# A change to a kernel

A Trainium2 kernel in raw Bass. Each change is traced through the code before it is run; then its result is given, and at the end why.

## The inputs

From the reference program:

~~~python
D_MODEL = 1024
BATCH = 1
SEQ = 1024
DEPTH = 1
DEC_BATCH = 8
DEC_SEQ = 1
PAST_LEN = 2048
PAGE_SIZE = 128
MIX_W = D_MODEL
ATTN_W = MIX_W // 2
POOL_W = MIX_W - ATTN_W
HEAD_DIM = 64
N_HEADS = ATTN_W // (2 * HEAD_DIM)
V_DIM = 2 * HEAD_DIM
IN_COLS = 3 * ATTN_W + POOL_W
POOL_WINDOWS = (2, 4, 8, 16)
N_POOL_GROUPS = len(POOL_WINDOWS)
POOL_GW = POOL_W // N_POOL_GROUPS
POOL_BUF = max(POOL_WINDOWS) - 1
ROPE_THETA = 10000.0
Q_BLOCK = 128
N_EXPERTS = 64
TOP_K = 8
N_EXPERT_GROUPS = 8
TOPK_GROUPS = 4
EXPERT_DIM = 256
SHARED_DIM = 256
ROUTED_SCALE = 2.5
MOE_BLOCK = 128
EPS = 1e-6
kernel_name = "hybrid_diffattn_pool_moe_step"
~~~

The reference program's inputs, by name, type and shape:

~~~text
x_prompt: float32 [1, 1024, 1024]
x_sample: float32 [8, 1, 1024]
c_prompt: float32 [1, 1024]
c_sample: float32 [8, 1024]
cache_k: float32 [1, 160, 128, 4, 128]
cache_v: float32 [1, 160, 128, 4, 128]
state_pool: float32 [1, 8, 15, 512]
page_table: int32 [8, 16]
ada_w: float32 [1, 1024, 6144]
ada_b: float32 [1, 6144]
pre_mix_g: float32 [1, 1024]
post_mix_g: float32 [1, 1024]
pre_ffn_g: float32 [1, 1024]
post_ffn_g: float32 [1, 1024]
w_in: float32 [1, 1024, 2048]
w_out: float32 [1, 1024, 1024]
lambda_q1: float32 [1, 64]
lambda_k1: float32 [1, 64]
lambda_q2: float32 [1, 64]
lambda_k2: float32 [1, 64]
subln_g: float32 [1, 128]
pool_w: float32 [1, 4, 128, 128]
pool_scale: float32 [1, 512]
router_w: float32 [1, 1024, 64]
router_bias: float32 [1, 64]
expert_w_gate: float32 [1, 64, 1024, 256]
expert_w_up: float32 [1, 64, 1024, 256]
expert_w_down: float32 [1, 64, 256, 1024]
shared_w_gate: float32 [1, 1024, 256]
shared_w_up: float32 [1, 1024, 256]
shared_w_down: float32 [1, 256, 1024]
~~~

## The kernel

This version passes the check below. Parts that the changes do not touch are left out, as marked.

~~~python
import math
from contextlib import ExitStack, contextmanager
import numpy as np
import concourse.bass as bass
from concourse import mybir
F32 = mybir.dt.float32
I32 = mybir.dt.int32
U32 = mybir.dt.uint32
ALU = mybir.AluOpType
ACT = mybir.ActivationFunctionType
AX_X = mybir.AxisListType.X
RED = bass.bass_isa.ReduceOp
P = 128
D = 1024
KC = D // P
SEQ = 1024
NT = SEQ // P
# ... lines 18 to 20 left out
NPG = PAST // PAGE
# ... lines 22 to 29 left out
NE = 64
TOPK = 8
EG = 8
# ... lines 33 to 38 left out
NTOK = SEQ + NS
NBLK = NTOK * TOPK // P + NE
NBLK += NBLK % 2
# ... lines 42 to 45 left out
def constants():
# ... lines 47 to 57 left out
    put("before", (r[:, None] < r[None, :]).astype(np.float32))
    put("ones", np.ones((P, P)))
# ... lines 60 to 66 left out
    first, later, prev, samp = [], [], [], []
# ... lines 68 to 81 left out
    put("iota_e", np.tile(np.arange(NE), (P, 1)))
    put("lower_g", np.tile((np.arange(EG)[None, :] < np.arange(EG)[:, None]).reshape(1, -1), (P, 1)))
    put("steps_128", np.tile(P * np.arange(1, 9), (P, 1)))
    put("steps_3", np.tile(SLOTS * np.arange(1, NE // SLOTS + 1), (P, 1)))
    put("block_id", r[:, None])
# ... lines 87 to 90 left out
    ids = np.stack([SEQ + r] + [t * P + r for t in range(NT)], 1)
    return np.concatenate([ids, np.full((P, TOK_STRIDE), NTOK)], 1).astype(np.int32)
class Step:
    def __init__(self, n, par, turn):
        self.n, self.par, self.turn = n, par, turn
    @property
    def next(self):
        return Step(self.n + 1, 1 - self.par, self.turn + self.par)
def fixed(n):
    return Step(n, n % 2, n // 2)
def wait(eng, sem, value):
    if not isinstance(value, int) or value > 0:
        eng.wait_ge(sem, value)
def addressed(eng, *aps):
    for ap in aps:
        if not isinstance(ap.offset, int):
            eng.lower_val(ap.offset * 4)
    return aps
class Own:
    def __init__(self, eng, sem):
        self.eng, self.sem, self.base, self.n = eng, sem, 0, 0
    def __call__(self, ins):
        ins.then_inc(self.sem, 1)
        self.n += 1
        return ins
# ... lines 116 to 127 stand in the diff
     pre_mix_g, post_mix_g, pre_ffn_g, post_ffn_g, w_in, w_out, lq1, lk1, lq2, lk2, subln_g, pool_w,
     pool_scale, router_w, router_bias, ew_gate, ew_up, ew_down, sw_gate, sw_up, sw_down, const_d, consti_d) = ins
    y_prompt, y_sample, k_prompt, v_prompt, pool_prompt, k_sample, v_sample, pool_sample = outs
    _, at = constants()
    ctx = ExitStack()
    with ctx:
        ctx.enter_context(nc.allow_non_contiguous_dma(reason="small tables"))
        base = nc.sbuf_base + (-nc.sbuf_base) % 64
        def place(name, kb, shape, dt=F32):
            return nc.alloc_sbuf_tensor_at(name, shape, dt, offset=base + int(kb * 1024))
        used = []
        def sem(name, keep=False):
            s = nc.alloc_semaphore(name)
            if not keep:
                used.append(s)
            return s
        def free_semaphores():
            nc.clear_and_free_semaphores(used)
            nc.all_engine_barrier()
            used.clear()
        def dram(name, shape, dt=F32):
            return nc.dram_tensor(name, shape, dt, kind="Internal").ap()
        ps = ctx.enter_context(nc.psum_tensor("ps", [P, 8, 512], F32))
        mod_d = dram("mod_d", (NS + 1, MODS * D))
        q_samp_d = dram("q_samp_d", (NS, AW))
# ... lines 153 to 156 left out
        h2_d = dram("h2_d", (NTOK + 1, D))
# ... lines 158 to 160 left out
        rows_d = dram("rows_d", (NBLK * P, D))
# ... lines 162 to 164 left out
        tbl = place("tbl", 14.75, [1, 512], I32)
# ... lines 166 to 169 left out
        def c(name, rows=P):
            a, b = at[name]
            return const[0:rows, a:b]
# ... lines 173 to 193 left out
        with nc.Block() as block:
            @block.sync
            def _(sp):
# ... lines 197 to 208 left out
                sp.dma_start(tbl[:, 0:NS * NPG], page_table.rearrange("a b -> (a b)").rearrange(
# ... lines 210 to 249 left out
            def _(dve):
# ... lines 251 to 277 left out
                dve.sem_inc(mods_made, 1)
# ... lines 279 to 320 left out
        with nc.Block() as block:
            @block.sync
            def _(sp):
# ... lines 324 to 330 left out
                def load_keys(s):
                    seq = s.n - 1
                    query, = addressed(sp, q_samp_d[bass.ds(seq, 1), :].rearrange("o d -> (o d)").partition_broadcast(P))
                    sp.wait_ge(prod_made, NPG * s.n)
                    sp.dma_start(qbc[s.par][:, :], query).then_inc(q_in[s.par], 16)
                    for g in range(NPG):
                        page = sp.value_load(tbl[0:1, bass.ds(seq * NPG + g, 1)], min_val=0, max_val=cache_k.shape[1] - 1)
                        keys, = addressed(sp, ck[bass.ds(page, 1)].rearrange("o p d -> p (o d)"))
                        sp.wait_ge(prod_made, NPG * seq + g - 3 + 2 * NPG)
# ... lines 340 to 352 left out
                sp.sem_inc(qT_out, 16)
# ... lines 354 to 377 left out
                with sp.Fori(0, 3) as it:
# ... lines 379 to 394 left out
            def _(pool):
# ... lines 396 to 403 left out
                pool.sem_inc(prod_made, 2 * NPG)
                products(fixed(1))
                with pool.Fori(0, 3) as it:
# ... lines 407 to 410 left out
            def _(act):
# ... lines 412 to 438 left out
                act.sem_inc(qkT_here, 1)
# ... lines 440 to 452 left out
                with act.Fori(0, 3) as it:
# ... lines 454 to 458 left out
            def _(pe):
# ... lines 460 to 466 left out
                def project(s, rows):
                    pe.wait_ge(hT_here, s.n + 1)
                    for bank, col, done, free in ((4, 3 * AW, z_proj, z_here), (5, 2 * AW, v_proj, v_here),
# ... lines 470 to 474 left out
                        if done is not None:
                            m.then_inc(done, 1)
# ... lines 477 to 502 left out
                pe.sem_inc(qk_tr, 1)
# ... lines 504 to 523 left out
                with pe.Fori(0, 3) as it:
# ... lines 525 to 529 left out
            def _(dve):
# ... lines 531 to 555 left out
                def rope(s, rows):
# ... lines 557 to 567 left out
                    dve.sem_inc(rope_read, 1)
# ... lines 569 to 572 left out
                    dve.sem_inc(qk_ready, 1)
# ... lines 574 to 586 left out
                dve.sem_inc(qs_ready, 1)
# ... lines 588 to 600 left out
                with own.loop(3, 14) as it:
# ... lines 602 to 633 left out
        w_made, wt_tr, wt_here, pv_done, o_here, o_sq = (
            sem("w_made"), sem("wt_tr"), sem("wt_here"), sem("pv_done"), sem("o_here"), sem("o_sq"))
        ms2, rt2, o_scaled, oT_tr, mixh_here, mixh_out = (
            sem("ms2"), sem("rt2"), sem("o_scaled"), sem("oT_tr"), sem("mixh_here"), sem("mixh_out"))
# ... lines 638 to 642 left out
        with nc.Block() as block:
            @block.sync
            def _(sp):
                sp.dma_start(w_out_sb[:, :, :], w_out[0].rearrange("(c p) n -> p c n", p=P)).then_inc(w_out_here, 16)
                sp.wait_ge(zeroed, 3)
                with sp.Fori(0, NH) as hd:
                    top, low = addressed(sp, qT_d[bass.ds(hd, 1), 0:HD, :].rearrange("o p t -> p (o t)"),
                                         qT_d[bass.ds(hd, 1), HD:P, :].rearrange("o p t -> p (o t)"))
                    sp.wait_ge(qz_free, hd + CR_QZ)
                    sp.dma_start(qz[0][0:HD, :], top).then_inc(qz_in, 16)
                    sp.dma_start(qz[1][HD:P, :], low).then_inc(qz_in, 16)
                    for j in range(2):
                        row, = addressed(sp, v_samp_d[bass.ds(2 * hd + j, 1), :])
                        sp.wait_ge(dec_mm, 2 * hd + j - 1 + CR_DECM)
                        sp.dma_start(vnew[j][:, :], row).then_inc(vn_in[j], 16)
                    for q in range(2 * NPG):
                        page = sp.value_load(tbl[0:1, bass.ds(hd * (2 * NPG) + q, 1)], min_val=0, max_val=cache_v.shape[1] - 1)
                        vals, = addressed(sp, cv[bass.ds(page, 1)].rearrange("o p d -> p (o d)"))
                        sp.wait_ge(v_used, hd * (2 * NPG) + q - 7 + CR_V)
                        sp.dma_start(vring[q % 8][:, :], vals).then_inc(v_in[q % 8], 16)
                sp.wait_ge(mixs_here, 1)
                sp.dma_start(mix_d[0, :, 0:NH, 0:NS], mixs[:, :, :]).then_inc(mixs_out, 16)
                sp.wait_ge(mixs_out, 16)
            @block.gpsimd
            def _(pool):
                pool.wait_ge(dmax, 1)
                pool.partition_all_reduce(dm[:, 1, :], dm[:, 0, :], P, RED.max).then_inc(gmax, 1)
                pool.wait_ge(dsum, 1)
                pool.partition_all_reduce(dm[:, 3, :], dm[:, 2, :], P, RED.add).then_inc(gsum, 1)
            @block.scalar
            def _(act):
                act.sem_inc(exp_done[0], CR_EXP)
                act.sem_inc(exp_done[1], CR_EXP)
                act.sem_inc(wt_here, CR_WT)
                act.sem_inc(dec_here, CR_DEC)
                act.sem_inc(mixh_here, CR_MIX)
                act.sem_inc(mixh_out, 16)
# ... lines 680 to 686 stand in the diff
                    def turned(i):
                        s = hd * NT + i
                        act.wait_ge(wt_tr, s + 1 + CR_WTT)
                        act.wait_ge(pv_done, s - 1 + CR_PV)
                        act.activation(wtsT[i % 2][:, 0:i + 1, :], ps[:, 4:6, :].rearrange("p b (k t) -> p (b k) t", t=P)[:, 0:i + 1],
# ... lines 692 to 703 stand in the diff
                            act.activation(exps[i % 2][m][:, 0:(i + 1) * P],
                                           ps[:, 2 * m:2 * m + 2, :].rearrange("p b t -> p (b t)")[:, 0:(i + 1) * P], ACT.Exp,
                                           bias=s2[i % 2][:, m:m + 1], accum_out=s2[i % 2][:, 2 + m:3 + m]).then_inc(exp_done[m], 1)
                        if i >= 1:
                            turned(i - 1)
                        if i >= 2:
                            square(i - 2)
                    turned(NT - 1)
                    square(NT - 2)
# ... lines 713 to 719 stand in the diff
                    act.activation(mixh[:, :, :], ps[:, 4:6, :].rearrange("p b (k t) -> p (b k) t", t=P), ACT.Copy,
                                   scale=subln[:, 0:1]).then_inc(mixh_here, 1)
                    act.wait_ge(mixh_here, hd + 1 + CR_MIX)
                    act.dma_start(mix_to, mixh[:, :, :]).then_inc(mixh_out, 16)
                act.wait_ge(od_ms, 1)
                act.activation(sd[:, 2:3], sd[:, 1:2], ACT.Sqrt).then_inc(od_rt, 1)
                act.wait_ge(mixh_out, 16 * NH + 16)
            @block.tensor
            def _(pe):
                pe.sem_inc(wt_tr, CR_WTT)
                pe.sem_inc(pv_done, CR_PV)
# ... lines 731 to 737 stand in the diff
                    def scores(i):
                        s = hd * NT + i
                        if i == 0:
                            pe.wait_ge(qz_in, 32 * hd + 32)
                        for m in range(2):
                            pe.wait_ge(exp_done[m], s + CR_EXP)
                            for b in range(i // 4 + 1):
                                n = min(512, (i + 1) * P - 512 * b)
                                last = pe.matmul(ps[:, 2 * m + b, 0:n], qz[m][:, i * P:(i + 1) * P],
                                                 kT[:, bass.ds(hd, 1), 512 * b:512 * b + n].rearrange("p o t -> p (o t)"),
                                                 start=True, stop=True)
                            c0 = (i % 4) * P
                            last = pe.matmul(ps[:, 2 * m + i // 4, c0:c0 + P], ident, c("causal"), start=False, stop=True,
                                             skip_group_check=True)
                            last.then_inc(s_done[m], 1)
                        if i == NT - 1:
                            pe.wait_ge(s_done[1], hd * NT + NT)
                            pe.sem_inc(qz_free, 1)
                    def values(i):
                        for j in range(4):
                            q = 4 * i + j
                            seq, g = 2 * hd + q // NPG, q % NPG
                            if g == 0:
                                pe.wait_ge(dec_here, seq + CR_DEC)
                                pe.matmul(ps[:, 7, 0:NH], zero[:, :], zero[:, 0:NH], start=True, stop=True)
                            pe.wait_ge(v_in[q % 8], 64 * hd + 16 * (q // 8 + 1))
                            for h in range(NH):
                                last = pe.matmul(ps[:, 7, h:h + 1], vring[q % 8][:, h * P:(h + 1) * P],
                                                 wV[:, bass.ds(seq, 1), g, h:h + 1].rearrange("p o h -> p (o h)"),
                                                 start=False, stop=True, skip_group_check=True)
                            last.then_inc(v_used, 1)
                            if g == NPG - 1:
                                pe.wait_ge(vn_in[q // NPG], 16 * hd + 16)
                                for h in range(NH):
                                    last = pe.matmul(ps[:, 7, h:h + 1], vnew[q // NPG][:, h * P:(h + 1) * P],
                                                     wV[0:1, bass.ds(seq, 1), NPG, h:h + 1].rearrange("p o h -> p (o h)"),
                                                     start=False, stop=True, skip_group_check=True)
                                last.then_inc(dec_mm, 1)
                    def turn(i):
                        s = hd * NT + i
                        pe.wait_ge(w_made, s + 1 + CR_W)
                        pe.wait_ge(wt_here, s + CR_WT)
                        if i == 0:
                            pe.wait_ge(mixh_here, hd + CR_MIX)
# ... lines 782 to 784 left out
                    def product(i):
                        s = hd * NT + i
                        pe.wait_ge(wt_here, s + 1 + CR_WT)
                        pe.wait_ge(o_here, s + CR_O)
                        for j in range(i + 1):
                            last = pe.matmul(ps[:, 6, 0:P], wtsT[i % 2][:, j, :], v_all[:, j, bass.ds(hd * P, P)],
# ... lines 791 to 800 left out
                    pe.wait_ge(o_scaled, hd + 1)
                    for i in range(NT):
                        last = pe.transpose(ps[:, 4 + i // 4, (i % 4) * P:(i % 4 + 1) * P], o_h[:, i, :], ident)
                    last.then_inc(oT_tr, 1)
# ... lines 805 to 809 left out
            def _(dve):
                own = Own(dve, dve2)
                dve.sem_inc(w_made, CR_W)
                dve.sem_inc(o_here, CR_O)
# ... lines 814 to 837 left out
                with own.loop(NH, 8 * 3 + 1) as hd:
                    def maxima(i):
                        s = hd * NT + i
# ... lines 841 to 845 left out
                    def combine(i):
                        s = hd * NT + i
# ... lines 848 to 859 left out
                    def o_copy(i):
                        dve.wait_ge(pv_done, hd * NT + i + 1 + CR_PV)
# ... lines 862 to 871 left out
                    dve.wait_ge(o_sq, hd * NT + NT)
                    dve.tensor_scalar(so[:, 8:16], so[:, 0:8], 1.0 / P, EPS, ALU.mult, ALU.add).then_inc(ms2, 1)
                    dve.wait_ge(rt2, hd + 1)
# ... lines 875 to 878 left out
                    dve.wait_ge(oT_tr, hd + 1)
# ... lines 880 to 901 left out
        rw = place("rw", 85, [P, KC, NE])
        msamp = place("msamp", 87, [NS, 3, D])
        lg = place("lg", 99, [P, T9, NE])
        sig = place("sig", 101.5, [P, T9, NE])
        sel = place("sel", 104, [P, T9, NE])
        mask = place("mask", 106.5, [P, T9, NE])
        pairs = place("pairs", 109, [P, T9 * EG, 28])
        cmp_a = place("cmp_a", 117, [P, T9 * EG, EG])
        cmp_b = place("cmp_b", 119.5, [P, T9 * EG, EG])
        onehot = place("onehot", 122, [P, T9 * TOPK, NE])
        picked = place("picked", 140, [P, T9 * TOPK, NE])
# ... lines 913 to 922 left out
        first_b = place("first_b", 200, [P, NE])
        first_r = place("first_r", 200.25, [P, NE])
        rbias = place("rbias", 200.5, [P, NE])
        bt = place("bt", 200.75, [P, 8])
        bt_i = place("bt_i", 200.8125, [P, 4], I32)
        nbT = place("nbT", 201, [NE, P])
        tots = place("tots", 109, [P, T9, NE])
        cntc = place("cntc", 112, [NE, P, 8])
# ... lines 931 to 945 left out
        sig_here, mask_made, rank_mm, nbT_made, first_mm, addr_made, bt_made, bt_out, tok_out = (
            sem("sig_here"), sem("mask_made"), sem("rank_mm"), sem("nbT_made"), sem("first_mm"), sem("addr_made"),
# ... lines 948 to 951 left out
        with nc.Block() as block:
            @block.sync
            def _(sp):
# ... lines 955 to 963 left out
                def stores(s):
                    a, rows = tokens(s)
                    x1_to, h2_to = x1_d[bass.ds(a, rows), :], h2_d[bass.ds(a, rows), :]
# ... lines 967 to 974 left out
                for j in range(2):
                    sp.sem_inc(x1_out[j], 16)
                    sp.sem_inc(h2_out[j], 16)
                    sp.sem_inc(h2T_out[j], 16)
# ... lines 979 to 984 left out
                sp.dma_start(h2_d[NTOK:NTOK + 1, :].rearrange("o (a b) -> (o a) b", a=2),
                             zrow[:, :]).then_inc(z_out, 16)
                stores(fixed(0))
                with sp.Fori(0, 3) as it:
# ... lines 989 to 1001 left out
                sp.dma_start(tbl[:, :], blk_d.rearrange("(o b) c -> o (b c)", o=1)).then_inc(bt_in, 16)
                sp.wait_ge(bt_in, 16)
            @block.gpsimd
            def _(pool):
                pool.wait_ge(addr_made, 1)
                for t in range(T9):
                    rows = NS if t == 0 else P
                    for k in range(TOPK):
                        pool.indirect_dma_start(
                            out=tok_d[:, :], out_offset=bass.IndirectOffsetOnAxis(ap=addr[0:rows, t * TOPK + k:t * TOPK + k + 1], axis=0),
                            in_=consti[0:rows, t:t + 1], in_offset=None).then_inc(tok_out, 16)
                pool.wait_ge(tok_out, 16 * T9 * TOPK)
            @block.scalar
            def _(act):
                def body(s, rows):
# ... lines 1017 to 1029 left out
                    act.activation(lg[0:rows, bass.ds(s.n, 1), :].rearrange("p o e -> p (o e)"), ps[0:rows, 6, 0:NE],
# ... lines 1031 to 1033 left out
                with act.Fori(0, NT // 2) as it:
# ... lines 1035 to 1039 left out
            def _(pe):
# ... lines 1041 to 1048 left out
                def route(s, rows):
# ... lines 1050 to 1053 left out
                                            c("ident", rows)[:, 0:rows])
                    last.then_inc(h2_tr, 1)
                    pe.wait_ge(h2T_here, s.n + 1)
                    wait(pe, lg_here, s.n)
                    for k in range(KC):
                        last = pe.matmul(ps[0:rows, 6, 0:NE], h2T[s.par][:, k, 0:rows], rw[:, k, :], start=(k == 0), stop=(k == KC - 1))
                    last.then_inc(r_mm, 1)
                pe.wait_ge(w_out_here, 16)
                pe.wait_ge(rw_in, 16)
                out(fixed(0), NS)
                out(fixed(1), P)
                route(fixed(0), NS)
                with pe.Fori(0, 3) as it:
                    for s in (Step(2 * it + 1, 1, it), Step(2 * it + 2, 0, it + 1)):
                        out(s.next, P)
                        route(s, P)
                out(fixed(8), P)
                route(fixed(7), P)
                route(fixed(8), P)
                pe.wait_ge(mask_made, 1)
                for t in range(T9):
                    dst = ps[:, 0, t * NE:(t + 1) * NE] if t < NT else ps[:, 1, 0:NE]
                    pe.matmul(dst, c("before"), mask[:, t, :], start=True, stop=(t == 0))
                    for u in range(t):
                        pe.matmul(dst, c("ones"), mask[:, u, :], start=False, stop=(u == t - 1))
                for t in range(T9):
# ... lines 1080 to 1086 stand in the diff
                def body(s, rows, g1, b2, a2):
                    m = ps[0:rows, 2 * s.par:2 * s.par + 2, :].rearrange("p b n -> p (b n)")
                    x1, t = x1b[s.par][0:rows, :], t3[0:rows, :]
                    dve.wait_ge(ss_here, s.n + 1)
                    dve.tensor_scalar(s3[0:rows, 1:2], s3[0:rows, 0:1], 1.0 / D, EPS, ALU.mult, ALU.add).then_inc(ms_a, 1)
                    dve.wait_ge(rt_a, s.n + 1)
                    own(dve.reciprocal(s3[0:rows, 3:4], s3[0:rows, 2:3]))
                    own.wait()
                    wait(dve, h2_made, s.n)
                    dve.scalar_tensor_tensor(out=t, in0=m, scalar=s3[0:rows, 3:4], in1=g1, op0=ALU.mult, op1=ALU.mult
                                             ).then_inc(t_made, 1)
                    dve.wait_ge(t_made, s.n + 1)
                    dve.wait_ge(xr_in[s.par], 16 * s.turn + 16)
                    dve.wait_ge(x1_out[s.par], 16 * s.turn + 16)
                    dve.tensor_tensor(x1, t, xr[s.par][0:rows, :], ALU.add).then_inc(x1_made, 1)
                    dve.wait_ge(x1_made, s.n + 1)
                    own(dve.scalar_tensor_tensor(out=t, in0=x1, scalar=1.0, in1=x1, op0=ALU.mult, op1=ALU.mult,
                                                 accum_out=s3[0:rows, 4:5]))
                    own.wait()
                    dve.tensor_scalar(s3[0:rows, 5:6], s3[0:rows, 4:5], 1.0 / D, EPS, ALU.mult, ALU.add).then_inc(ms_b, 1)
                    dve.wait_ge(rt_b, s.n + 1)
                    own(dve.reciprocal(s3[0:rows, 7:8], s3[0:rows, 6:7]))
                    own.wait()
                    own(dve.scalar_tensor_tensor(out=t, in0=x1, scalar=s3[0:rows, 7:8], in1=a2, op0=ALU.mult, op1=ALU.mult))
                    own.wait()
                    dve.wait_ge(h2_out[s.par], 16 * s.turn + 16)
# ... lines 1113 to 1121 left out
                with own.loop(NT // 2, 8) as it:
                    for s in (Step(2 * it + 1, 1, it), Step(2 * it + 2, 0, it + 1)):
                        body(s, P, mods[:, G1, :], mods[:, B2, :], mods[:, A2, :])
                def do(ins):
                    own(ins)
                    own.wait()
                dve.wait_ge(rb_in, 16)
                dve.wait_ge(sig_here, 1)
                do(dve.tensor_tensor(sel[:, :, :], sig[:, :, :], rbias[:, :].unsqueeze(1).to_broadcast([P, T9, NE]), ALU.add))
                selg = sel.rearrange("p t (g e) -> p (t g) e", g=EG)
                at_pair = 0
                for d in range(1, EG):
                    own(dve.tensor_tensor(pairs[:, :, at_pair:at_pair + EG - d], selg[:, :, 0:EG - d], selg[:, :, d:EG], ALU.add))
                    at_pair += EG - d
                own.wait()
                do(dve.tensor_reduce(gsc[:, :], pairs[:, :, :], AX_X, ALU.max))
# ... lines 1138 to 1141 left out
                own(dve.tensor_tensor(ca, other, this, ALU.is_gt))
                do(dve.tensor_tensor(cb, other, this, ALU.is_equal))
                do(dve.tensor_tensor(cmp_b.rearrange("p a h -> p (a h)").rearrange("p (t q) -> p t q", t=T9),
                                     cmp_b.rearrange("p a h -> p (a h)").rearrange("p (t q) -> p t q", t=T9),
                                     c("lower_g").unsqueeze(1).to_broadcast([P, T9, EG * EG]), ALU.mult))
                do(dve.tensor_tensor(cmp_a[:, :, :], cmp_a[:, :, :], cmp_b[:, :, :], ALU.add))
                do(dve.tensor_reduce(grank[:, :], cmp_a[:, :, :], AX_X, ALU.add))
                do(dve.tensor_scalar(grank[:, :], grank[:, :], float(TOPG) - 0.5, NEG, ALU.is_gt, ALU.mult))
                do(dve.tensor_tensor(selg, selg, grank[:, :].unsqueeze(2).to_broadcast([P, T9 * EG, EG]), ALU.add))
# ... lines 1151 to 1156 left out
                do(dve.tensor_copy(top_f[:, :], top_i.rearrange("p t k -> p (t k)")))
                do(dve.tensor_tensor(onehot[:, :, :], top_f[:, :].unsqueeze(2).to_broadcast([P, T9 * TOPK, NE]),
                                     c("iota_e").unsqueeze(1).to_broadcast([P, T9 * TOPK, NE]), ALU.is_equal))
                oh = onehot.rearrange("p (t k) e -> p t k e", k=TOPK)
                do(dve.tensor_reduce(mask[:, :, :], onehot.rearrange("p (t k) e -> p t e k", k=TOPK), AX_X, ALU.add))
                dve.tensor_scalar(mask[:, 0, :], mask[:, 0, :], c("is_sample"), None, ALU.mult).then_inc(mask_made, 1)
                pk = picked.rearrange("p (t k) e -> p t k e", k=TOPK)
                do(dve.tensor_tensor(pk, oh, sig[:, :, :].unsqueeze(2).to_broadcast([P, T9, TOPK, NE]), ALU.mult))
                do(dve.tensor_reduce(wraw.rearrange("p t k -> p (t k)"), picked[:, :, :], AX_X, ALU.add))
                do(dve.tensor_reduce(wsum[:, 0, :], wraw[:, :, :], AX_X, ALU.add))
                do(dve.reciprocal(wsum[:, 1, :], wsum[:, 0, :]))
                do(dve.scalar_tensor_tensor(out=route_w[:, :, :], in0=wraw[:, :, :], scalar=SCALE_ROUTED,
                                            in1=wsum[:, 1, :].unsqueeze(2).to_broadcast([P, T9, TOPK]), op0=ALU.mult, op1=ALU.mult))
                dve.wait_ge(rank_mm, 1)
                do(dve.tensor_tensor(cntc[:, :, :], ps[0:NE, 3, 0:P].unsqueeze(2).to_broadcast([NE, P, 8]),
                                     c("steps_128", NE).unsqueeze(1).to_broadcast([NE, P, 8]), ALU.is_gt))
                do(dve.tensor_reduce(nbT[:, :], cntc[:, :, :], AX_X, ALU.add))
                dve.tensor_scalar(nbT[:, :], nbT[:, :], 1.0, None, ALU.add).then_inc(nbT_made, 1)
                dve.wait_ge(first_mm, 1)
                own(dve.tensor_copy(first_b[:, :], ps[:, 4, 0:NE]))
                do(dve.tensor_scalar(first_r[:, :], ps[:, 4, 0:NE], float(P), None, ALU.mult))
                do(dve.tensor_tensor(tots[:, :, :], ps[:, 0:2, :].rearrange("p b n -> p (b n)")[:, 0:T9 * NE].rearrange(
                    "p (t e) -> p t e", e=NE), first_r[:, :].unsqueeze(1).to_broadcast([P, T9, NE]), ALU.add))
                do(dve.tensor_tensor(pk, oh, tots[:, :, :].unsqueeze(2).to_broadcast([P, T9, TOPK, NE]), ALU.mult))
                do(dve.tensor_reduce(dst_f[:, :], picked[:, :, :], AX_X, ALU.add))
                do(dve.tensor_copy(dst_i[:, :], dst_f[:, :]))
                own(dve.tensor_scalar(addr[:, :], dst_i[:, :], P - 1, 8, ALU.bitwise_and, ALU.logical_shift_left))
                do(dve.tensor_scalar(dst_t[:, :], dst_i[:, :], 7, None, ALU.logical_shift_right))
                dve.tensor_tensor(addr[:, :], addr[:, :], dst_t[:, :], ALU.bitwise_or).then_inc(addr_made, 1)
                own(dve.tensor_scalar(sel[:, 0, :], first_b[:, :], c("block_id"), None, ALU.is_le))
                do(dve.tensor_scalar(sel[:, 1, :], first_b[:, :], c("block_id"), None, ALU.is_equal))
                own(dve.tensor_reduce(bt[:, 4:5], sel[:, 0, :], AX_X, ALU.add))
                do(dve.tensor_reduce(bt[:, 2:3], sel[:, 1, :], AX_X, ALU.add))
# ... lines 1190 to 1196 stand in the diff
        free_semaphores()
        w_gu = place("w_gu", 41, [P, SLOTS, 2, KC * F])
        w_dn = place("w_dn", 89, [P, SLOTS, FC * D])
        xg = [place(f"xg{j}", 113 + 4 * j, [P, D]) for j in range(2)]
        xT = [place(f"xT{j}", 121 + 4 * j, [P, KC, P]) for j in range(2)]
        sg = [place(f"sg{j}", 129 + j, [P, F]) for j in range(2)]
        hb = [place(f"hb{j}", 131 + j, [P, F]) for j in range(2)]
        hT = [place(f"hT{j}", 133 + j, [P, FC, P]) for j in range(2)]
        yb = [place(f"yb{j}", 135 + 4 * j, [P, D]) for j in range(2)]
        tokb = place("tokb", 143, [P, NBLK + 2], I32)
        idx = [place(f"idx{j}", 143.75 + j / 16, [P, 1], I32) for j in range(2)]
        tokb_in = sem("tokb_in")
        we_in = [sem(f"we_in{j}") for j in range(2)]
        xg_in = [sem(f"xg_in{j}") for j in range(2)]
        rows_out = [sem(f"rows_out{j}") for j in range(2)]
        x_tr, xT_here, gu_mm, sg_here, hb_made, h_tr, hbT_here, dn_mm, y_here, idx_here = (
            sem("x_tr"), sem("xT_here"), sem("gu_mm"), sem("sg_here"), sem("hb_made"), sem("h_tr"), sem("hbT_here"),
            sem("dn_mm"), sem("y_here"), sem("idx_here"))
        dve4, pool4 = sem("dve4"), sem("pool4")
# ... lines 1216 to 1221 stand in the diff
                sp.sem_inc(dn_mm, CR_DN)
# ... lines 1223 to 1229 stand in the diff
                        slot = sp.value_load(tbl[0:1, bass.ds(b * 4 + 1, 1)], min_val=0, max_val=SLOTS - 1)
                        new = sp.value_load(tbl[0:1, bass.ds(b * 4 + 2, 1)], min_val=0, max_val=1)
                        computed = sp.lower_val(b + 1)
                        sp.wait_ge(we_in[j], WE * (it + 1))
                        sp.wait_ge(dn_mm, computed)
                        for n, w in enumerate((ew_gate, ew_up)):
                            sp.dma_start(w_gu[:, bass.ds(slot, 1), n, :].rearrange("p o f -> p (o f)"),
                                         w[0][bass.ds(e, 1)].rearrange("o (p k) f -> p (o k f)", k=KC),
                                         cond=new).then_inc(we_in[j], 16)
# ... lines 1239 to 1267 stand in the diff
                        act.wait_ge(hb_made, b + 1)
                        act.activation(sg[j][:, :], ps[:, 2 + j, 0:F], ACT.Sigmoid).then_inc(sg_here, 1)
                    for j in range(2):
                        b = 2 * it + j
                        act.wait_ge(dn_mm, b + 1 + CR_DN)
                        act.wait_ge(rows_out[j], 16 * it + 16)
                        act.activation(yb[j][:, :], ps[:, 4 + 2 * j:6 + 2 * j, :].rearrange("p b n -> p (b n)"),
# ... lines 1275 to 1282 stand in the diff
                    pe.wait_ge(xg_in[j], 16 * it + 16)
                    wait(pe, xT_here, b)
                    for k in range(KC):
                        last = pe.transpose(ps[:, k // 4, (k % 4) * P:(k % 4 + 1) * P], xg[j][:, k * P:(k + 1) * P], ident)
                    last.then_inc(x_tr, 1)
                def gate_up(b, it, j, slot):
                    pe.wait_ge(we_in[j], WE * (it + 2))
                    pe.wait_ge(xT_here, b + 1)
                    pe.wait_ge(hbT_here, b + 1)
                    for k in range(KC):
                        last = pe.matmul(ps[:, 2 + j, :].rearrange("p (a f) -> p a f", a=2), xT[j][:, k, :],
                                         w_gu[:, bass.ds(slot, 1), :, k * F:(k + 1) * F].rearrange("p o a f -> p (o a) f"),
                                         start=(k == 0), stop=(k == KC - 1))
                    last.then_inc(gu_mm, 1)
                def turn_h(b, j):
                    pe.wait_ge(hb_made, b + 1 + CR)
                    for ch in range(FC):
                        last = pe.transpose(ps[:, 2 + j, ch * P:(ch + 1) * P],
                                            hb[j].rearrange("t (p c) -> t c p", c=FC)[:, ch, :], ident)
                    last.then_inc(h_tr, 1)
                def down(b, j, slot):
                    pe.wait_ge(hbT_here, b + 1 + CR)
                    pe.wait_ge(y_here, b + 1)
                    for half in range(2):
                        for ch in range(FC):
                            last = pe.matmul(ps[:, 4 + 2 * j + half, :], hT[j][:, ch, :],
                                             w_dn[:, bass.ds(slot, 1), ch * D + 512 * half:ch * D + 512 * half + 512],
                                             start=(ch == 0), stop=(ch == FC - 1))
                    last.then_inc(dn_mm, 1)
# ... lines 1312 to 1318 stand in the diff
                        gate_up(2 * it + j, it, j, slots[j])
                    for j in range(2):
                        b = 2 * it + j
                        turn_h(b, j)
                        turn(b + 2, it + 1, j)
                        down(b, j, slots[j])
            @block.vector
            def _(dve):
                own = Own(dve, dve4)
                def x_copy(b, j):
                    dve.wait_ge(x_tr, b + 1 + CR)
                    dve.wait_ge(gu_mm, b - 1)
                    dve.tensor_copy(xT[j].rearrange("p k t -> p (k t)"),
                                    ps[:, 0:2, :].rearrange("p b n -> p (b n)")).then_inc(xT_here, 1)
                def swiglu(b, j):
                    dve.wait_ge(sg_here, b + 1)
                    dve.wait_ge(h_tr, b + 1)
                    own(dve.tensor_tensor(sg[j][:, :], sg[j][:, :], ps[:, 2 + j, 0:F], ALU.mult))
                    own.wait()
                    dve.tensor_tensor(hb[j][:, :], sg[j][:, :], ps[:, 2 + j, F:2 * F], ALU.mult).then_inc(hb_made, 1)
                def h_copy(b, j):
                    dve.wait_ge(h_tr, b + 1 + CR)
                    dve.wait_ge(dn_mm, b + 2)
                    dve.tensor_copy(hT[j].rearrange("p c t -> p (c t)"), ps[:, 2 + j, 0:F]).then_inc(hbT_here, 1)
                dve.sem_inc(hbT_here, CR)
                dve.sem_inc(h_tr, CR)
                for b in range(2):
# ... lines 1346 to 1352 stand in the diff
                    swiglu(b1, 1)
                    x_copy(b0 + 2, 0)
                    h_copy(b1, 1)
                    x_copy(b1 + 2, 1)
        s_gu = place("s_gu", 41, [P, 2, KC * F])
        s_dn = place("s_dn", 57, [P, FC, D])
        rk = [place(f"rk{j}", 65 + 32 * j, [P, TOPK, D]) for j in range(2)]
        hx = [place(f"hx{j}", 129 + 4 * j, [P, KC, P]) for j in range(2)]
        xr5 = [place(f"xr5_{j}", 137 + 4 * j, [P, D]) for j in range(2)]
        h5 = place("h5", 145, [P, F])
        sg5 = place("sg5", 146, [P, F])
        hT5 = place("hT5", 147, [P, FC, P])
        acc = [place(f"acc{j}", 148 + 4 * j, [P, D]) for j in range(2)]
        g2s = place("g2s", 156, [NS, D])
        junk5 = place("junk5", 160, [P, D])
        s5 = place("s5", 164, [P, 8])
        wk = place("wk", 164.25, [P, TOPK])
        didx = [place(f"didx{j}", 164.5 + j / 8, [P, TOPK], I32) for j in range(2)]
        sw_in, g2s_in = sem("sw_in"), sem("g2s_in")
        hx_in = [sem(f"hx_in{j}") for j in range(2)]
        xr5_in = [sem(f"xr5_in{j}") for j in range(2)]
        rk_in = [sem(f"rk_in{j}") for j in range(2)]
        y_out = [sem(f"y_out{j}") for j in range(2)]
        gu5, sg5_here, h5_made, h5_tr, hT5_here, dn5, summed, ss5, ms5, rt5, y_made, didx_here = (
            sem("gu5"), sem("sg5_here"), sem("h5_made"), sem("h5_tr"), sem("hT5_here"), sem("dn5"), sem("summed"),
            sem("ss5"), sem("ms5"), sem("rt5"), sem("y_made"), sem("didx_here"))
        dn5_read, dve5, pool5 = sem("dn5_read"), sem("dve5"), sem("pool5")
        with nc.Block() as block:
            @block.sync
            def _(sp):
# ... lines 1383 to 1397 left out
                for j in range(2):
                    sp.sem_inc(y_out[j], 16)
# ... lines 1400 to 1406 left out
                with sp.Fori(0, 3) as it:
# ... lines 1408 to 1416 left out
            def _(pool):
                own = Own(pool, pool5)
                def gather(s, rows):
                    wait(pool, summed, s.n - 1)
                    own(pool.tensor_copy(didx[s.par][:, :], dst_i[:, bass.ds(s.n * TOPK, TOPK)]))
                    own.wait()
                    pool.sem_inc(didx_here, 1)
                    for k in range(TOPK):
                        pool.indirect_dma_start(out=rk[s.par][0:rows, k, :], out_offset=None, in_=rows_d[:, :],
                                                in_offset=bass.IndirectOffsetOnAxis(ap=didx[s.par][0:rows, k:k + 1], axis=0)
                                                ).then_inc(rk_in[s.par], 16)
                gather(fixed(0), NS)
                gather(fixed(1), P)
                gather(fixed(2), P)
                with own.loop(3, 2) as it:
                    for s in (Step(2 * it + 3, 1, it + 1), Step(2 * it + 4, 0, it + 2)):
                        gather(s, P)
            @block.scalar
            def _(act):
# ... lines 1436 to 1444 left out
                with act.Fori(0, NT // 2) as it:
# ... lines 1446 to 1448 left out
            def _(pe):
# ... lines 1450 to 1470 left out
                with pe.Fori(0, NT // 2) as it:
# ... lines 1472 to 1474 left out
            def _(dve):
                own = Own(dve, dve5)
                def body(s, rows, g2):
# ... lines 1478 to 1495 left out
                    for k in range(1, TOPK):
                        ins = dve.scalar_tensor_tensor(out=y, in0=rk[s.par][0:rows, k, :], scalar=wk[0:rows, k:k + 1], in1=y,
# ... lines 1498 to 1513 left out
                with own.loop(NT // 2, 2 * 10) as it:
# ... lines 1515 to 1537 left out
~~~

## The check

Each version is built for the chip and then run in the instruction-level simulator with its race detector on. The run must end, and the outputs must be finite and agree with the reference within bounds. A version can fail by a data race, a semaphore race, a deadlock, NaN or inf, wrong values, a read of memory that it has not written, or a refusal by the build. The simulator fills memory that was never written with NaN and refuses most reads of bytes that still belong to an earlier tile. The race detector takes semaphore waits and drains, with what follows from them, as order. Queue order serves between TensorE's matmuls and transposes, except in the row-tile case below; on another engine it does not order a compute instruction's write after an earlier compute instruction's read, whatever the distance. It also counts as data races, when nothing orders them, two engines on one PSUM bank and 32-partition quadrant, reads included; two matmuls from different row tiles of one tiling mode into one bank and quadrant; and two Pool instructions in which different Q7 cores both read or both write the same 16 partitions, the cores being counted from each operand's start partition. A wait on an engine's compute instruction covers its earlier compute instructions. Most reads of SBUF or PSUM bytes last written under another tensor's name are refused, padding included.

## Change 1, to the kernel above

~~~diff
--- before.py
+++ after.py
@@ -116,12 +116,17 @@
     def wait(self):
         self.eng.wait_ge(self.sem, self.base + self.n)
     @contextmanager
-    def loop(self, count, per):
+    def pass_over(self, loop, per):
         start = self.base + self.n
-        with self.eng.Fori(0, count) as i:
+        with loop as i:
             self.base, self.n = i * per + start, 0
             yield i
             assert self.n == per, f"{self.n} steps in the loop, not {per}"
+    @contextmanager
+    def loop(self, count, per):
+        start = self.base + self.n
+        with self.pass_over(self.eng.Fori(0, count), per) as i:
+            yield i
         self.base, self.n = start + count * per, 0
 def build(nc, ins, outs):
     (x_prompt, x_sample, c_prompt, c_sample, cache_k, cache_v, state_pool, page_table, ada_w, ada_b,
@@ -680,7 +685,7 @@
                 act.wait_ge(sc_sub, 1)
                 scf = sc.rearrange("p s g c -> p (s g c)")
                 act.activation(scf, scf, ACT.Exp).then_inc(sc_exp, 1)
-                def decoded(seq, n):
+                def decoded(seq):
                     act.wait_ge(dec_mm, seq + 1 + CR_DECM)
                     act.activation(oTs[:, bass.ds(seq * NH, NH)], ps[:, 7, 0:NH], ACT.Copy).then_inc(dec_here, 1)
                 with act.Fori(0, NH) as hd:
@@ -692,12 +697,13 @@
                                        ACT.Copy).then_inc(wt_here, 1)
                     def square(i):
                         act.wait_ge(o_here, hd * NT + i + 1 + CR_O)
-                        wait(act, o_sq, hd * NT + i) if i else None
+                        if i:
+                            act.wait_ge(o_sq, hd * NT + i)
                         act.activation(junk[:, :], o_h[:, i, :], ACT.Square, accum_out=so[:, i:i + 1]).then_inc(o_sq, 1)
                     for i in range(NT):
                         s = hd * NT + i
                         if i == NT // 2:
-                            decoded(2 * hd, 0)
+                            decoded(2 * hd)
                         for m in range(2):
                             act.wait_ge(nmax_here[m], s + 1)
                             act.wait_ge(w_made, s - 1 + CR_W)
@@ -713,7 +719,7 @@
                     square(NT - 1)
                     act.wait_ge(ms2, hd + 1)
                     act.activation(so[:, 16:24], so[:, 8:16], ACT.Sqrt).then_inc(rt2, 1)
-                    decoded(2 * hd + 1, 1)
+                    decoded(2 * hd + 1)
                     mix_to, = addressed(act, mix_d[1:NT + 1, :, bass.ds(hd, 1), :].rearrange("n p o t -> p n (o t)"))
                     act.wait_ge(oT_tr, hd + 1)
                     act.wait_ge(mixh_out, 16 * hd + 16)
@@ -731,7 +737,6 @@
                 pe.sem_inc(dec_mm, CR_DECM)
                 pe.sem_inc(qz_free, CR_QZ)
                 pe.sem_inc(v_used, CR_V)
-                pe.sem_inc(oT_tr, 1) if False else None
                 pe.wait_ge(zeroed, 3)
                 pe.wait_ge(wv_made, 1)
                 with pe.Fori(0, NH) as hd:
@@ -1080,7 +1085,8 @@
                     last = pe.matmul(ps[0:NE, 3, 0:P], mask[:, t, :], c("ones"), start=(t == 0), stop=(t == T9 - 1))
                 last.then_inc(rank_mm, 1)
                 pe.wait_ge(nbT_made, 1)
-                pe.matmul(ps[:, 4, 0:NE], nbT[:, :], c("before", NE)[:, 0:NE], start=True, stop=True).then_inc(first_mm, 1)
+                pe.matmul(ps[:, 4, 0:NE], nbT[:, :], c("before", NE)[:, 0:NE], start=True, stop=True)
+                pe.matmul(ps[:, 4, NE:NE + 1], nbT[:, :], c("ones", NE)[:, 0:1], start=True, stop=True).then_inc(first_mm, 1)
             @block.vector
             def _(dve):
                 own = Own(dve, dve3)
@@ -1190,7 +1196,8 @@
                 do(dve.tensor_scalar(bt[:, 0:1], bt[:, 4:5], -1.0, None, ALU.add))
                 do(dve.tensor_scalar(sel[:, 2, 0:NE // SLOTS], c("steps_3"), bt[:, 0:1], None, ALU.is_le))
                 do(dve.tensor_reduce(bt[:, 5:6], sel[:, 2, 0:NE // SLOTS], AX_X, ALU.add))
-                own(dve.memset(bt[:, 3:4], 0.0))
+                own(dve.scalar_tensor_tensor(out=bt[:, 3:4], in0=ps[:, 4, NE:NE + 1], scalar=c("block_id"),
+                                             in1=ps[:, 4, NE:NE + 1], op0=ALU.is_gt, op1=ALU.mult))
                 do(dve.scalar_tensor_tensor(out=bt[:, 1:2], in0=bt[:, 5:6], scalar=-float(SLOTS), in1=bt[:, 0:1],
                                             op0=ALU.mult, op1=ALU.add))
                 dve.tensor_copy(bt_i[:, :], bt[:, 0:4]).then_inc(bt_made, 1)
@@ -1216,6 +1223,13 @@
         WE = 48
         CR_DN = SLOTS
         CR = 2
+        @contextmanager
+        def pairs_of_blocks(eng):
+            with eng.Fori(0, NBLK // 2) as it:
+                with eng.If(eng.value_load(tbl[0:1, bass.ds(it * 8 + 3, 1)], min_val=0, max_val=NBLK)):
+                    yield it
+        def pairs_done(eng):
+            return (eng.value_load(tbl[0:1, 3:4], min_val=NE, max_val=NBLK) + 1) // 2
         with nc.Block() as block:
             @block.sync
             def _(sp):
@@ -1223,7 +1237,7 @@
                 for j in range(2):
                     sp.sem_inc(we_in[j], WE)
                 sp.dma_start(tokb[:, :], tok_d.rearrange("(p s) o -> p (s o)", p=P)[:, 0:NBLK + 2]).then_inc(tokb_in, 16)
-                with sp.Fori(0, NBLK // 2) as it:
+                with pairs_of_blocks(sp) as it:
                     for j in range(2):
                         b = 2 * it + j
                         e = sp.value_load(tbl[0:1, bass.ds(b * 4, 1)], min_val=0, max_val=NE - 1)
@@ -1239,29 +1253,33 @@
                         sp.dma_start(w_dn[:, bass.ds(slot, 1), :].rearrange("p o f -> p (o f)"),
                                      ew_down[0][bass.ds(e, 1)].rearrange("o (p c) n -> p (o c n)", c=FC),
                                      cond=new).then_inc(we_in[j], 16)
+                done = sp.lower_val(WE * (pairs_done(sp) + 1))
                 for j in range(2):
-                    sp.wait_ge(we_in[j], WE * (NBLK // 2 + 1))
+                    sp.wait_ge(we_in[j], done)
             @block.gpsimd
             def _(pool):
                 own = Own(pool, pool4)
                 pool.sem_inc(x_tr, CR)
                 pool.wait_ge(tokb_in, 16)
-                with own.loop(NBLK // 2 + 1, 2) as it:
+                def gather(b, j):
+                    pool.wait_ge(x_tr, b + 1)
+                    own(pool.tensor_copy(idx[j][:, :], tokb[:, bass.ds(b, 1)]))
+                    own.wait()
+                    pool.sem_inc(idx_here, 1)
+                    pool.indirect_dma_start(out=xg[j][:, :], out_offset=None, in_=h2_d[:, :],
+                                            in_offset=bass.IndirectOffsetOnAxis(ap=idx[j][:, 0:1], axis=0)
+                                            ).then_inc(xg_in[j], 16)
+                for j in range(2):
+                    gather(j, j)
+                with own.pass_over(pairs_of_blocks(pool), 2) as it:
                     for j in range(2):
-                        b = 2 * it + j
-                        pool.wait_ge(x_tr, b + 1)
-                        own(pool.tensor_copy(idx[j][:, :], tokb[:, bass.ds(b, 1)]))
-                        own.wait()
-                        pool.sem_inc(idx_here, 1)
-                        pool.indirect_dma_start(out=xg[j][:, :], out_offset=None, in_=h2_d[:, :],
-                                                in_offset=bass.IndirectOffsetOnAxis(ap=idx[j][:, 0:1], axis=0)
-                                                ).then_inc(xg_in[j], 16)
+                        gather(2 * it + 2 + j, j)
             @block.scalar
             def _(act):
                 for j in range(2):
                     act.sem_inc(rows_out[j], 16)
                 act.sem_inc(hb_made, CR)
-                with act.Fori(0, NBLK // 2) as it:
+                with pairs_of_blocks(act) as it:
                     for j in range(2):
                         b = 2 * it + j
                         act.wait_ge(gu_mm, b + 1)
@@ -1275,8 +1293,9 @@
                                        ACT.Copy).then_inc(y_here, 1)
                         act.wait_ge(y_here, b + 1 + CR)
                         act.dma_start(rows_d[bass.ds(b * P, P), :], yb[j][:, :]).then_inc(rows_out[j], 16)
+                done = act.lower_val(16 * (pairs_done(act) + 1))
                 for j in range(2):
-                    act.wait_ge(rows_out[j], 16 * (NBLK // 2) + 16)
+                    act.wait_ge(rows_out[j], done)
             @block.tensor
             def _(pe):
                 def turn(b, it, j):
@@ -1312,7 +1331,7 @@
                 pe.sem_inc(y_here, CR)
                 for b in range(2):
                     turn(b, 0, b)
-                with pe.Fori(0, NBLK // 2) as it:
+                with pairs_of_blocks(pe) as it:
                     slots = [pe.value_load(tbl[0:1, bass.ds((2 * it + j) * 4 + 1, 1)], min_val=0, max_val=SLOTS - 1)
                              for j in range(2)]
                     for j in range(2):
@@ -1346,7 +1365,7 @@
                     dve.wait_ge(x_tr, b + 1 + CR)
                     dve.tensor_copy(xT[b].rearrange("p k t -> p (k t)"),
                                     ps[:, 0:2, :].rearrange("p b n -> p (b n)")).then_inc(xT_here, 1)
-                with own.loop(NBLK // 2, 2) as it:
+                with own.pass_over(pairs_of_blocks(dve), 2) as it:
                     b0, b1 = 2 * it, 2 * it + 1
                     swiglu(b0, 0)
                     h_copy(b0, 0)
~~~

### Trace

1. Hunks in order.
   - `Own.loop` is split into `pass_over` and `loop`.
   - `decoded` loses an unused argument, the conditional wait in `square` becomes an `if`, and a dead `if False` line goes.
   - PE adds a matmul into `ps[:, 4, NE:NE + 1]`, and `first_mm` moves onto it.
   - DVE writes `bt[:, 3:4]` from PSUM bank 4 instead of with a memset.
   - `pairs_of_blocks` and `pairs_done` read column 3 of `tbl`.
   - SP, Pool, ACT, PE and DVE loops run under an `If`. The final waits on `we_in` and `rows_out` use a register value. Pool's first two gathers are peeled.

2. `Own`. `loop` records `start`, runs `pass_over`, then sets `base = start + count * per`, as before. For `own.loop(3, 14)`, trip 0 has base start, trip 1 start+14, trip 2 start+28. These are the same values as before.

3. Attention edits. `square(0)` issues no `o_sq` wait, and `square(i)` for i≥1 waits for `hd * NT + i`. In the loop `hd * NT + i` is not a Python int, so `wait` would also have issued it. For hd≥1 the old helper waited on the same expression. `decoded` never used `n`. The generated program is unchanged here.

4. New matmul. The stationary operand is `nbT[:, :]`, [64,128], and the moving operand is `c("ones", NE)[:, 0:1]`, [64,1]. The output is [128,1], fp32, column 64 of bank 4. Both operands start at partition 0 with K=64. The result on partition p is the sum over experts of `nbT[e, p]`, and every column of `nbT` holds the same block count since the count matmul multiplies by ones. So each partition gets the total T.
   Does `start=True` harm columns 0:64? The Trainium skill's PSUM page says that only bits are cleared, not data, and that earlier group is finished. `first_mm` on the later matmul covers the earlier one, since matmuls complete in program order. DVE waits `first_mm` before reading the bank, and no later PE write to bank 4 is printed in that block.

5. Size of T. NTOK is 1032 with NS=8, so NBLK = 8256//128 + 64 = 128, already even. Each expert takes 1 plus the number of steps its count exceeds, at most count//128 + 1. Hence 64 ≤ T ≤ 64+64 = 128. The bounds `min_val=NE, max_val=NBLK` fit the intended value. The table has 128 rows of 4 words, 512 in all, and the last index, it=63, is 507.

6. Intended value of `bt[:, 3:4]`: (T > p) * T, so T for p < T and 0 after. Pair `it` runs if 2*it < T. With T=65, it=32 reads block 64: 64 < 65, runs. It=33 reads block 66: 0, skipped. `pairs_done` = 66//2 = 33, matching trips 0..32. With T=128 all 64 run, and (129)//2 = 64.

7. Operands of that instruction. The lines are `in0=ps[:, 4, NE:NE + 1], scalar=c("block_id")` and `in1=ps[:, 4, NE:NE + 1]`. The pointer scalar is [P,1] in SBUF, which is legal. Both tensor inputs, however, come from PSUM. Is that allowed for the vector engine? The Trainium skill's PSUM page says a VectorE instruction may take at most one tensor input from PSUM, and that a second is read as zeros without a report by the chip. The exemptions are pointer scalars and the match-load pairs. `in1` is neither: it is a full tensor stream, even with one column. Equal addresses do not make it one input.
   Other printed DVE instructions keep to one: `swiglu` uses `sg[j]` and one `ps`, `body` uses `in0=m` with SBUF `g1`, and `cntc` pairs `ps` with a constant. So the new operand pair breaks a hardware rule.

8. Consequence if it were built and run as the chip does. `in1` = 0 gives `bt[:, 3:4]` = 0 on every partition. `tbl[0, 3]` is 0, every `If` is false, and no pair stores to `rows_d`. `pairs_done` would load 0 against `min_val=NE` of 64. The later `rk` gathers would read rows of `rows_d` that no one wrote. That version could not give right outputs either. A check of operand legality in the build comes before all of this.

9. Order around the instruction. `own(...)` replaces `own(...)`, so the count is unchanged. The following `do` waits its own count, which covers the earlier instruction, and `bt_i` is copied after that. No race there.

10. Pool. The two peeled gathers use 2 increments, so `pass_over` starts at 2 and trip it has base 2*it+2. Trip 0 gathers blocks 2 and 3, waiting `x_tr` ≥ 3 and 4. With CR=2 these mean transposes 0 and 1 are done, freeing `xg[0]` and `xg[1]`. The last trip for T=128 gathers 128 and 129, inside `tokb`'s NBLK+2 columns. PE consumes them in `turn(b + 2, it + 1, j)`, waiting `xg_in` at 16*it+32. Per buffer, 1 + it+1 gathers give exactly that. Nothing is left in flight.

11. Final waits. `we_in[j]` begins at 48 and gets three increments of 16 per pair. After n pairs it is 48*(n+1), equal to `WE * (pairs_done + 1)`. `rows_out[j]` begins at 16 and reaches 16*(n+1), also equal. No hang for the intended T. DVE's `pass_over` starts at 0 with 2 steps from `swiglu` twice: matches `per`.

12. Skipped blocks. Routed destinations lie in blocks below T, all executed, so the intended skipping leaves no needed row of `rows_d` unwritten. Every engine reads the same `tbl` words, filled in the previous block with `bt_in` waited. The exact handling of `eng.If` on a loaded value is not printed, and nothing suspicious is seen in it.

13. Weighing. The loop rewrite, counts and skipping logic hold together. One fault stands: `scalar_tensor_tensor` with `in0` and `in1` both in PSUM. It is certain on every schedule and would be met at build as an illegal operand. If the build let it by, the zeros would spoil the block table, with unwritten rows or wrong values after. The forecast is a refusal by the build; the remaining doubt is whether this rule is enforced by the builder or modelled at all.

Verdict before the run: the build refuses it (chance of passing: 24 in 100).

### Result

The version was refused by the build.

~~~text
ValueError: I-6627: both tensor inputs of this Vector instruction are in PSUM, and the engine takes the second as zeros. Copy one of them to SBUF first
  line 1555, in kernel: r = run_bass_kernel_spmd(nc, [arrays], core_ids=[0])
~~~

## Trying a fix

Step 7 found this fault: the refused pair is `in0` and `in1`, both `ps[:, 4, NE:NE + 1]`, in the write of `bt[:, 3:4]`. A repair can have the total in SBUF; column 6 of `bt` has no other printed use. No other printed Vector instruction has such a pair.

~~~diff
--- before.py
+++ after.py
@@ -1197,6 +1197,7 @@
                 do(dve.tensor_scalar(sel[:, 2, 0:NE // SLOTS], c("steps_3"), bt[:, 0:1], None, ALU.is_le))
                 do(dve.tensor_reduce(bt[:, 5:6], sel[:, 2, 0:NE // SLOTS], AX_X, ALU.add))
-                own(dve.scalar_tensor_tensor(out=bt[:, 3:4], in0=ps[:, 4, NE:NE + 1], scalar=c("block_id"),
-                                             in1=ps[:, 4, NE:NE + 1], op0=ALU.is_gt, op1=ALU.mult))
+                do(dve.tensor_copy(bt[:, 6:7], ps[:, 4, NE:NE + 1]))
+                own(dve.scalar_tensor_tensor(out=bt[:, 3:4], in0=bt[:, 6:7], scalar=c("block_id"),
+                                             in1=bt[:, 6:7], op0=ALU.is_gt, op1=ALU.mult))
                 do(dve.scalar_tensor_tensor(out=bt[:, 1:2], in0=bt[:, 5:6], scalar=-float(SLOTS), in1=bt[:, 0:1],
                                             op0=ALU.mult, op1=ALU.add))
~~~

The copy has one PSUM input, and the next instruction reads only SBUF. `do` waits for the copy, so the column is ready, and its extra count lies outside any loop with a fixed `per`. `bt` already has eight columns, so no space is added. The remaining risk is a fault the refusal hid: the `If` on a loaded value, the register waits after the loops, or the bound `min_val=NE`. The counts in the trace support a pass. Chance of passing: 79 in 100.

The patched version passed the check.

The run confirms that reading the total from SBUF cures the fault, and that the loops under `If`, the peeled gathers and the register waits hold together in this check; no run tested any of them alone, and the patched version was not run on a chip. The copy and its `do` add one instruction and one wait that the new read needs. No part of the change is given up.

## Why change 1 failed

The rule that decides the case is on the Trainium skill's page on PSUM: a VectorE instruction may take at most one tensor input from PSUM. Pointer scalars are outside the count, and two inputs at the same address are still two. Before the change the line was `own(dve.memset(bt[:, 3:4], 0.0))`, which has no tensor input, so the rule could not apply.

On a chip. The build refuses this version, so no program exists and nothing reaches a chip.

The trace in hindsight. The forecast was right, and by the right cause: step 7 decided it by setting both operands against the one-PSUM-input rule. The result settles the doubt left in step 13, since the build enforces that rule. The failing version was never run, so steps 10 to 12 had no test there; the patched version, which keeps those lines, passed and bears them out for this check's inputs. Step 12 rested on the unprinted handling of `eng.If`, and step 5 took `NS` as 8 with its definition left out.

To carry over. When a memset or an SBUF operand of a Vector instruction is replaced by PSUM reads, count the tensor inputs that lie in PSUM, the same column given twice counting as two. At most one may lie there. Pointer scalars and the inputs of the match-load pairs that step 7 names are left out of that count.
